# A change to a kernel

A Trainium2 kernel in raw Bass. Each change is traced through the code before it is run; then its result is given, and at the end why.

## The inputs

From the reference program:

~~~python
D_MODEL = 1024
BATCH = 1
SEQ = 2048
DEPTH = 1
ATTN_HEADS = 8
ATTN_KV_HEADS = 2
ATTN_HEAD_DIM = 64
ATTN_GROUP = ATTN_HEADS // ATTN_KV_HEADS
WINDOW = 128
ATTN_BLOCK = 128
ROT_DIM = ATTN_HEAD_DIM // 4
ROPE_THETA = 500000.0
ATTN_Q_WIDTH = ATTN_HEADS * ATTN_HEAD_DIM
ATTN_KV_WIDTH = ATTN_KV_HEADS * ATTN_HEAD_DIM
DN_HEADS = 4
DN_KEY_DIM = 128
DN_VAL_DIM = 128
DN_CONV = 4
DN_CHUNK = 64
DN_K_WIDTH = DN_HEADS * DN_KEY_DIM
DN_V_WIDTH = DN_HEADS * DN_VAL_DIM
DN_CONV_DIM = 2 * DN_K_WIDTH + DN_V_WIDTH
MIX_WIDTH = ATTN_Q_WIDTH + DN_V_WIDTH
FFN_HIDDEN = ((-(-8 * D_MODEL // 3) + 255) // 256) * 256
NORM_EPS = 1e-6
IN_SPLIT_SIZES = (ATTN_Q_WIDTH, ATTN_KV_WIDTH, ATTN_KV_WIDTH, DN_CONV_DIM,
                  DN_HEADS, DN_HEADS, DN_V_WIDTH, D_MODEL, D_MODEL)
IN_WIDTH = sum(IN_SPLIT_SIZES)
kernel_name = "hybrid_swa_sink_gdn_swiglu_adaln"
F32 = jnp.float32
_drawn_inputs = setup_inputs
def setup_inputs(seed: int = 0) -> dict:
    key = jax.random.key(seed)
    ks = jax.random.split(key, 24)
    D = D_MODEL
    def nrm(k, shape, fan_in):
        return jax.random.normal(k, shape, F32) * (fan_in ** -0.5)
    def gain(k, shape):
        return 1.0 + 0.02 * jax.random.normal(k, shape, F32)
    x = jax.random.normal(ks[0], (BATCH, SEQ, D), F32)
    c = jax.random.normal(ks[1], (BATCH, D), F32)
    offset = jax.random.randint(ks[2], (BATCH, 1), 0, 4096, dtype=jnp.int32)
    positions = offset + jnp.arange(SEQ, dtype=jnp.int32)[None, :]
    dt = jnp.exp(jax.random.uniform(ks[13], (DEPTH, DN_HEADS), F32,
                                    jnp.log(0.001), jnp.log(0.1)))
    return {
        "x": x,
        "c": c,
        "positions": positions,
        "ada_w": nrm(ks[3], (DEPTH, D, 6 * D), D),
        "ada_b": 0.01 * jax.random.normal(ks[4], (DEPTH, 6 * D), F32),
        "norm1_g": gain(ks[5], (DEPTH, D)),
        "w_in": nrm(ks[6], (DEPTH, D, IN_WIDTH), D),
        "conv_w": nrm(ks[7], (DEPTH, DN_CONV, 1, DN_CONV_DIM), DN_CONV),
        "q_norm_g": gain(ks[8], (DEPTH, ATTN_HEAD_DIM)),
        "k_norm_g": gain(ks[9], (DEPTH, ATTN_HEAD_DIM)),
        "sinks": 0.5 * jax.random.normal(ks[10], (DEPTH, ATTN_HEADS), F32),
        "a_log": jnp.log(jax.random.uniform(ks[11], (DEPTH, DN_HEADS), F32, 1.0, 16.0)),
        "dt_bias": dt + jnp.log(-jnp.expm1(-dt)),
        "dn_norm_g": gain(ks[12], (DEPTH, DN_VAL_DIM)),
        "w_branch": nrm(ks[14], (DEPTH, MIX_WIDTH, D), ATTN_Q_WIDTH),
        "w_out": nrm(ks[15], (DEPTH, D, D), D),
        "norm2_g": gain(ks[16], (DEPTH, D)),
        "w_gate_up": nrm(ks[17], (DEPTH, D, 2 * FFN_HIDDEN), D),
        "w_down": nrm(ks[18], (DEPTH, FFN_HIDDEN, D), FFN_HIDDEN),
    }
def setup_inputs(seed=0):
    import zlib
    import numpy as np
    out = dict(_drawn_inputs(seed))
    spreads = {}
    factors = {'ada_b': 3.852,
     'norm1_g': 6.297,
     'q_norm_g': 36.043,
     'k_norm_g': 33.046,
     'sinks': 200.0,
     'dn_norm_g': 22.564,
     'norm2_g': 15.323}
    for name, (base, spread) in spreads.items():
        noise = np.random.default_rng([zlib.crc32(name.encode()), seed]).standard_normal(out[name].shape)
        drawn = base * np.exp(spread * noise) if base else spread * noise
        out[name] = __import__('jax').numpy.asarray(drawn.astype(out[name].dtype))
    for name, factor in factors.items():
        out[name] = (out[name] * factor).astype(out[name].dtype)
    return out
~~~

## The kernel

This version passes the check below. Parts that the changes do not touch are left out, as marked.

~~~python
import concourse.bass as bass
from concourse import mybir
import numpy as np
P = 128
D = 1024
SEQ = 2048
HEADS, KV_HEADS, HEAD_DIM = 8, 2, 64
GROUP = HEADS // KV_HEADS
ROT = HEAD_DIM // 4
THETA = 500000.0
DN_HEADS, DN_DIM, TAPS = 4, 128, 4
FFN = 2816
EPS = 1e-6
KD = D // P
BLK = 512
# ... lines 16 to 18 left out
ATW = QKW + KV_HEADS * HEAD_DIM
# ... lines 20 to 35 left out
U_AT = U_DN + DNT
U_Z = U_AT + 2 * (ATW // 256)
U_GATE = U_Z + 4
U_BRANCH = U_GATE + 2 * KD
# ... lines 40 to 46 left out
J_AT = J_DN + DNT
J_Z = J_AT + 2 * 3
J_GATE = J_Z + 4
J_BRANCH = J_GATE + 2 * KD
# ... lines 51 to 69 left out
def sequence():
    units, banks = [], []
    for b in range(NB):
# ... lines 73 to 76 left out
        units += [(U_Z + h, "bank") for h in range(DN_HEADS)]
        units += [(U_GATE + i, "bank") for i in range(2 * KD)] + [(U_BRANCH + i, "two banks") for i in range(KD)]
# ... lines 79 to 82 left out
def emptied(b, j, who):
    return BANKS[:b * J_PER + j].count(who)
# ... lines 85 to 114 left out
N_GATE = len(GATE_ORDER)
DOWN_PRODUCTS = (1, 2, 6, 5, 7, 3, 4)
# ... lines 117 to 136 left out
def sum_tasks():
    first = (2, 3, 10, 11, 12, 13, 14, 5) + tuple(range(15, N_GATE))
    order = [(GATE_ORDER[n][0], {2: "c11", 3: "c12", 7: "c22", 4: "hid"}[GATE_ORDER[n][1]])
             for n in first if GATE_ORDER[n][1] in (2, 3, 7, 4)]
# ... lines 141 to 143 left out
    def __init__(self, sem, per, before=0):
        self.sem, self.per, self.before = sem, per, before
    def at(self, b, n):
        return b * self.per + (self.before + n)
def layer_program(nc, x, cond, pos, ada_w, ada_bc, g1, g2, qkg, sinks, a_log, dt_bias, conv_w,
# ... lines 149 to 164 left out
    h_hi, o = at("h_hi", [P, KD, BLK], fp32r, zone1)
    h_lo, top[0] = at("h_lo", [P, KD, BLK], fp32r, o)
# ... lines 167 to 369 left out
    def sig(name, per, before=0):
# ... lines 371 to 432 left out
    parked = [sig(f"parked{k}", 128) for k in range(2)]
# ... lines 434 to 488 left out
    with nc.Block() as block:
        @block.sync
        def _(sp):
# ... lines 492 to 575 left out
            for b in range(NB):
                for u in range(U_PER):
                    if u in (U_Z + 2, U_GATE, U_GATE + 2, U_GATE + 4):
                        park(b, (u - U_Z - 2) // 2)
                    if u == U_GATE + 4:
                        gather(b)
                    if u == U_GATE + 11:
                        write_images(b)
                    if u == U_GATE + 6:
# ... lines 585 to 588 left out
                    if u == U_GATE + 12:
# ... lines 590 to 675 left out
                def load_residual(k):
                    side, first = ((0, 0), (1, 0), (1, 4), (0, 4))[k]
                    part = slice(first, first + 4)
# ... lines 679 to 717 left out
        def _(pool):
# ... lines 719 to 733 left out
            def keep(ap, pattern, base, mult, op=ALU.is_ge):
                pool.affine_select(out=ap, in_=ap, compare_op=op, fill=0.0, base=base, pattern=pattern,
# ... lines 736 to 818 left out
        def _(act):
# ... lines 820 to 830 left out
            def split(b, u):
                s = slot(b, u)
                if b * U_PER + u >= NB * U_PER:
                    return
                act.wait_ge(w_loaded[s], 16 * ((b * U_PER + u) // RING + 1))
                unit_used(b, u - RING)
                if b == 2 and u < RING:
                    act.wait_ge(p_used.sem, p_used.at(0, (229, 231, 227)[u]))
                act.activation(w_hi[s][:, :], w_raw[s][:, :], ACT.Copy).then_inc(w_high.sem, 1)
# ... lines 840 to 847 left out
            def norm_high(which, k):
                mod, source = (1, xs[:, k, :]) if which in (2, 6) else (0, nf[:, k % 2, :])
                act.wait_ge(n_scaled.sem, n_scaled.at(which, k + 1))
                act.activation(h_hi[:, k, :], source, ACT.Identity, bias=mod_b[:, mod, k:k + 1]).then_inc(n_high.sem, 1)
# ... lines 852 to 924 left out
            def store_quarter(b, k):
                be = b // 2
                side, first, done = ((0, 0, 8), (1, 0, 24), (1, 4, 20), (0, 4, 28))[k]
                for c in range(2):
                    part = slice(first + 2 * c, first + 2 * c + 2)
# ... lines 930 to 952 left out
            split(0, 0)
            act.wait_ge(ada_read, 2)
            norm_high(N_OPEN, 0)
            split(0, 1)
# ... lines 957 to 970 left out
            for b in range(NB):
                split(b, 2)
                channel_out(b, 0)
                split(b, 3)
# ... lines 975 to 979 left out
                for c in range(DNT + 1):
# ... lines 981 to 985 left out
                    if 2 <= c < DNT:
                        split(b, c + 2)
# ... lines 988 to 1016 left out
                def z_out(h):
                    act.wait_ge(full.sem, full.at(b, J_Z + h + 1))
                    act.activation(z_act[:, h, :], bank(J_Z + h), ACT.Silu).then_inc(a_evac, 1)
# ... lines 1020 to 1031 left out
                        last = act.activation(st_kd[t % 2][:, h, :], m(1)[:, h, :], ACT.Copy, scale=g_ed[:, t, h:h + 1])
                    last.then_inc(kd_ready.sem, 1)
                def key_decays(t):
                    act.wait_ge(masked.sem, masked.at(b, t + 1))
                    for h in range(DN_HEADS):
                        last = act.activation(t_dT[:, h, :], m(3)[:, h, :], ACT.Exp, bias=g_ngc[:, t, h:h + 1])
                    last.then_inc(decays.sem, 1)
                split(b, U_AT + 2)
                features(0)
                split(b, U_AT + 3)
                token_out(0)
                split(b, U_AT + 4)
                key_decays(0)
                features(1)
                split(b, U_AT + 5)
                token_out(1)
                split(b, U_Z)
                key_decays(1)
                features(2)
                split(b, U_Z + 1)
                token_out(2)
                split(b, U_Z + 2)
                act.drain()
                squares(0)
                key_decays(2)
                z_out(0)
                features(3)
                split(b, U_Z + 3)
                z_out(1)
# ... lines 1061 to 1068 stand in the diff
                    act.activation(kT[t % 2][:, :], m(1)[:, 0, :], ACT.Copy).then_inc(qT_ready.sem, 1)
                def own_scores(t, g):
                    act.wait_ge(scores.sem, scores.at(b, 2 * t + g + 1))
                    act.activation(by_parity(sc[:, 4 * g:4 * g + 4, 0:P]), halves(0), ACT.Copy).then_inc(own_copied.sem, 1)
                def exponentials(t, g):
                    act.wait_ge(maxed.sem, maxed.at(b, 2 * t + g + 1))
                    for h in range(4 * g, 4 * g + 4):
                        last = act.activation(sc[:, h, :], sc[:, h, :], ACT.Exp, bias=a_mx[:, h:h + 1],
                                              accum_out=a_sm[:, h:h + 1])
                    last.then_inc(exped.sem, 1)
                def normalise(t, g):
                    act.wait_ge(summed.sem, summed.at(b, 2 * t + g + 1))
                    for h in range(4 * g, 4 * g + 4):
                        last = act.activation(sc[:, h, 0:P], sc[:, h, 0:P], ACT.Copy, scale=a_sm[:, h:h + 1])
                    last.then_inc(probs_ready.sem, 1)
                def begin_inverse():
                    act.wait_ge(f_ready.sem, f_ready.at(b, NT))
                    flat = inv_c[:, :, :].rearrange("p r c -> p (r c)")
                    act.activation(inv_c[:, :, :], ones[0:NBASE * NC, 0:BASE].unsqueeze(1).to_broadcast([NBASE * NC, BASE, BASE]),
                                   ACT.Copy, scale=0.0)
                    act.drain()
                    act.activation(flat[:, 0:BASE * BASE:BASE + 1], ones[0:NBASE * NC, 0:BASE], ACT.Copy).then_inc(begun.sem, 1)
                def end_inverse():
                    act.wait_ge(inverted.sem, inverted.at(b, 1))
                    act.activation(nt_c[:, :, :], inv_c[:, :, :].rearrange("p r c -> p c r"), ACT.Copy
                                   ).then_inc(transposed.sem, 1)
                def attention_out(t):
                    act.wait_ge(attn_out.sem, attn_out.at(b, t + 1))
                    act.activation(oT[:, 0:4, t * P:t * P + P], m(0), ACT.Copy).then_inc(attn_saved.sem, 1)
                def gate_out(i):
                    act.wait_ge(full.sem, full.at(b, J_GATE + i + 1))
                    act.activation(gates[:, i, :], bank(J_GATE + i), ACT.Copy).then_inc(a_evac, 1)
                def keep_x(t):
                    act.wait_ge(x_prod.sem, x_prod.at(b, t + 1))
                    act.activation(block_of(lc_x, 1, 0, BASE), block_of(chain(t), 1, 0, BASE), ACT.Copy)
                    act.activation(block_of(lc_x, 3, 2, BASE), block_of(chain(t), 3, 2, BASE), ACT.Copy
                                   ).then_inc(x_ready.sem, 1)
                def keep_x2(t):
                    act.wait_ge(x2_prod.sem, x2_prod.at(b, t + 1))
                    act.activation(block_of(lc_x, 1, 0, 64), block_of(chain(t), 1, 0, 64), ACT.Copy).then_inc(x2_ready.sem, 1)
                def new_values(t):
                    act.wait_ge(z_prod.sem, z_prod.at(b, t + 1))
                    for h in range(DN_HEADS):
                        last = act.activation(lc_v[:, h, :], m(2)[:, h, :], ACT.Copy, scale=g_br[:, t, h:h + 1])
                    last.then_inc(v_ready.sem, 1)
                def out_squares(t):
# ... lines 1115 to 1121 stand in the diff
                    keep_qk(t)
                    if t == 0:
                        begin_inverse()
# ... lines 1125 to 1130 stand in the diff
                    squares(t + 1)
                    exponentials(t, 1)
                    normalise(t, 1)
                    split_gate(g + 2)
                    gate_out(g + 1)
                    if t == 1:
                        end_inverse()
                    split_gate(g + 3)
                    gate_out(g + 2)
                    attention_out(t)
                    gate_out(g + 3)
                act.wait_ge(at_ssq.sem, at_ssq.at(b, 3))
                squares(3)
                for t in (2, 3):
                    g, c = 4 + 2 * t, t - 2
                    split_gate(g)
                    keep_qk(t)
                    keep_x(c)
                    own_scores(t, 0)
                    gate_out(g)
                    keep_x2(c)
                    own_scores(t, 1)
                    for half in range(2):
                        exponentials(t, half)
                    normalise(t, 0)
                    new_values(c)
                    normalise(t, 1)
                    split_gate(g + 1)
                    out_squares(c)
                    gate_out(g + 1)
                    attention_out(t)
                split_gate(12)
                keep_x(2)
                keep_x2(2)
                gate_out(12)
                keep_x(3)
                new_values(2)
                split_gate(13)
                out_squares(2)
                keep_x2(3)
                act.activation(oA_hi[:, :, :], oT[:, 0:4, :], ACT.Copy).then_inc(oT_high.sem, 1)
                gate_out(13)
                split_gate(14)
                new_values(3)
# ... lines 1175 to 1180 stand in the diff
                act.activation(oD_hi[:, :, :], oT[:, 4:8, :], ACT.Copy).then_inc(oT_high.sem, 1)
                for i in range(KD + 1):
                    if i < KD:
                        split(b, U_BRANCH + i + 2)
                        act.activation(gates[:, 2 * i:2 * i + 2, :], gates[:, 2 * i:2 * i + 2, :], ACT.Sigmoid
                                       ).then_inc(gate_open.sem, 1)
                    if i:
                        act.wait_ge(mg_full.sem, mg_full.at(b, i))
                        act.activation(mg_hi[:, i - 1, :], br_m[(i - 1) % 2][:, :], ACT.Copy).then_inc(mg_high.sem, 1)
                    for k in SQUARE_AT.get(i, ()):
                        if k == 0:
                            act.wait_ge(x_loaded, 16 + 64 * ((1, 2, 4, 5)[b]))
                        norm_squares(N_NEXT[b], k, xs[:, k, :])
                split(b, U_OUT + 2)
                for i in range(8):
                    if b % 2:
                        act.wait_ge(x1_out.sem, x1_out.at(b, i + 1))
                        norm_squares(N_OUT[b], i, x1[:, i, :])
                    if i % 2:
                        park_tiles(b, i // 2)
                    if i < 5 or (b % 2 == 0 and i < 7):
                        split(b, U_OUT + i + 3)
                    elif b % 2 and i == 5:
                        high(b, 0)
                    elif b % 2 and i == 6:
                        high(b, 1)
                        high(b, 2)
                    for k in SCALE_AT.get(i, ()):
# ... lines 1209 to 1270 left out
                if b < LAST:
                    split(b + 1, 0)
                    split(b + 1, 1)
                store_quarter(b, 3)
        @block.vector
        def _(dve):
# ... lines 1277 to 1304 left out
            def split(b, u):
                s = slot(b, u)
                if b * U_PER + u >= NB * U_PER:
                    return
                dve.wait_ge(w_high.sem, b * U_PER + (u + 1))
                dve.tensor_tensor(w_lo[s][:, :], w_raw[s][:, :], w_hi[s][:, :].bitcast(fp32), ALU.subtract
                                  ).then_inc(w_ready.sem, 1)
# ... lines 1312 to 1327 left out
            def norm_low(which, k):
                mod, source = (1, xs[:, k, :]) if which in (2, 6) else (0, nf[:, k % 2, :])
                dve.wait_ge(n_high.sem, n_high.at(rank_of(which), k + 1))
                dve.scalar_tensor_tensor(h_lo[:, k, :], source, mod_b[:, mod, k:k + 1], h_hi[:, k, :].bitcast(fp32),
# ... lines 1332 to 1378 left out
            split(0, 0)
            first_low(0)
            first_scale(1)
            split(0, 1)
# ... lines 1383 to 1479 left out
            def add_down(be, p):
                first = 4 * DOWN_PRODUCTS.index(p)
# ... lines 1482 to 1554 left out
            for b in range(NB):
# ... lines 1556 to 1597 left out
                split(b, 2)
# ... lines 1599 to 1602 left out
                for c in range(DNT):
                    if c >= 2:
                        split(b, c + 2)
                    elif c == 1:
                        split(b, 3)
# ... lines 1608 to 1648 left out
                                      ).then_inc(vr_ready.sem, 1)
                def key_products(t):
                    dve.drain()
                    dve.wait_ge(gram.sem, gram.at(b, t + 1))
                    dve.wait_ge(decays.sem, decays.at(b, t + 1))
                    for h in range(DN_HEADS):
                        dve.scalar_tensor_tensor(st_nt[t % 2][:, h, :], m(0)[:, h, :], g_nbr[:, t, h:h + 1], t_dT[:, h, :],
                                                 ALU.mult, ALU.mult)
                    dve.tensor_tensor(st_at[t % 2][:, :, :], m(1), t_dT[:, :, :], ALU.mult).then_inc(f_ready.sem, 1)
                    q_cols = qkv[:, 0:4, HALO + t * P:HALO + t * P + P]
                    dve.tensor_tensor(q_cols, q_cols, t_E[:, :, :], ALU.mult).then_inc(q_decayed.sem, 1)
                dve.wait_ge(gc_high.sem, gc_high.at(b, 1))
                dve.tensor_tensor(gc_diag[32:GCK, :, :], gc_full[32:GCK, :, :], gc_diag[32:GCK, :, :].bitcast(fp32), ALU.subtract
                                  ).then_inc(gc_ready.sem, 1)
                split(b, U_AT + 2)
                dve.wait_ge(g_all.sem, g_all.at(b, 1))
                dve.tensor_scalar(g_negc[:, :, :], g_egc[:, :, :], -1.0, None, ALU.mult)
                if b < 2:
                    ada_sums(4 + 4 * b)
                key_norms(0)
                for t in range(NT):
                    split(b, U_AT + 2 * t + 3)
                    split(b, U_AT + 2 * t + 4)
                    key_products(t)
                    if b < 2:
                        modulation(4 + 4 * b + t)
                    if t < NT - 1:
                        if b < 2:
                            ada_sums(5 + 4 * b + t)
# ... lines 1678 to 1684 stand in the diff
                def max_scores(t, g):
                    wait_alone(dve, own_copied, own_copied.at(b, 2 * t + g + 1))
                    older = halves(1)
                    if t == 0 and b == 0:
                        if g:
                            dve.drain()
                        dve.tensor_scalar(by_parity(prev_sc[:, :, :]), older, neg_first[:, 0:1], None, ALU.add)
                        dve.drain()
                        older = by_parity(prev_sc[:, :, :])
                    dve.copy_predicated(out=by_parity(sc[:, 4 * g:4 * g + 4, 0:P]),
                                        mask=m_prev[:, :].unsqueeze(1).unsqueeze(1).to_broadcast([P, 2, 2, P]),
                                        data=older)
                    dve.drain()
                    dve.tensor_reduce(a_mx[:, 4 * g:4 * g + 4], sc[:, 4 * g:4 * g + 4, :], AX.X, ALU.max)
                    dve.drain()
                    dve.tensor_scalar(a_mx[:, 4 * g:4 * g + 4], a_mx[:, 4 * g:4 * g + 4], -1.0, None, ALU.mult
                                      ).then_inc(maxed.sem, 1)
                def split_probs(t, g):
                    dve.wait_ge(probs_turned.sem, probs_turned.at(b, 2 * t + g + 1))
                    dve.tensor_tensor(pT[g][0][:, :, :], m(g), each_head(tri[:, :]), ALU.mult)
                    dve.tensor_tensor(pT[g][1][:, :, :], m(g), each_head(gtm[:, :]), ALU.mult).then_inc(probsT_ready.sem, 1)
                def sweep(c):
                    n, w = BASE - 1 - c, c + 1
                    step = tmp_c[:, 0:n * w].rearrange("p (r c) -> p r c", c=w)
                    dve.drain()
                    dve.tensor_tensor(step, nt_c[:, c, c + 1:BASE].unsqueeze(2).to_broadcast([NBASE * NC, n, w]),
                                      inv_c[:, c:c + 1, 0:w].to_broadcast([NBASE * NC, n, w]), ALU.mult)
                    dve.drain()
                    return dve.tensor_tensor(inv_c[:, c + 1:BASE, 0:w], inv_c[:, c + 1:BASE, 0:w], step, ALU.add)
                def sweeps(first, count):
                    for c in range(first, first + count):
                        last = sweep(c)
                    if first + count == BASE - 1:
# ... lines 1718 to 1722 left out
                    last.then_inc(t_merged.sem, 1)
                def residual(t):
                    dve.wait_ge(ks_prod.sem, ks_prod.at(b, t + 1))
                    dve.wait_ge(vr_loaded.sem, vr_loaded.at(b, 16 * (t + 1)))
                    for h in range(DN_HEADS):
                        last = dve.scalar_tensor_tensor(lc_r[:, h, :], m(2)[:, h, :], g_negc[:, t, h:h + 1], lc_r[:, h, :],
                                                        ALU.mult, ALU.add)
                    last.then_inc(r_ready.sem, 1)
                def merge_u(t):
                    dve.wait_ge(up_prod.sem, up_prod.at(b, t + 1))
                    dve.tensor_copy(block_of(lc_u[t % 2], 0, 1, 64), block_of(chain(t), 0, 1, 64)).then_inc(u_merged.sem, 1)
                def update_state(t):
                    dve.wait_ge(kv_prod.sem, kv_prod.at(b, t + 1))
                    for h in range(DN_HEADS):
                        last = dve.scalar_tensor_tensor(state[:, h, :], state[:, h, :], g_dl[:, t, h:h + 1], m(2)[:, h, :],
                                                        ALU.mult, ALU.add)
                    last.then_inc(s_ready.sem, 1)
                def out_mean(t):
                    dve.wait_ge(o_sq.sem, o_sq.at(b, t + 1))
                    dve.tensor_reduce(o_ss[:, :], lc_v[:, :, :], AX.X, ALU.add)
                    dve.drain()
                    dve.scalar_tensor_tensor(o_ss[:, :], o_ss[:, :], 1.0 / DN_DIM, g_qe[:, t, :], ALU.mult, ALU.add
                                             ).then_inc(o_ssq.sem, 1)
                def out_gated(t):
                    dve.wait_ge(o_rstd.sem, o_rstd.at(b, t + 1))
                    dve.tensor_tensor(t_o[:, :, :], m(3), over_heads(o_rs[:, :]), ALU.mult).then_inc(o_ready.sem, 1)
                def delta_out(t):
                    dve.wait_ge(o_turned.sem, o_turned.at(b, t + 1))
# ... lines 1751 to 1757 stand in the diff
                    if t == 0:
                        split_gate(g)
                    sink_column()
                    max_scores(t, 0)
                    if t:
                        split_gate(g)
                    if t == 0:
                        dve.wait_ge(begun.sem, begun.at(b, 1))
                        dve.wait_ge(gathered.sem, gathered.at(b, 16 * NBASE))
                    sweeps(first, n0)
                    if t == 0:
                        split_gate(g + 1)
                    max_scores(t, 1)
                    if t:
                        split_gate(g + 1)
                    prepare(b, t + 1, 0)
                    sweeps(first + n0, n1)
                    if t:
                        split_gate(g + 2)
                        sweeps(first + n0 + n1, n2)
                    for half in range(2):
                        split_probs(t, half)
                    if t == 0:
                        split_gate(g + 2)
                    for step in range(1, 5):
                        prepare(b, t + 1, step)
                    split_gate(g + 3)
                    if t == 0:
                        sweeps(first + n0 + n1, n2)
                    first += n0 + n1 + n2
                for t in (2, 3):
                    g, c = 4 + 2 * t, t - 2
                    split_gate(g)
# ... lines 1791 to 1799 left out
                    if c:
                        out_gated(c - 1)
                    max_scores(t, 1)
                    merge_u(c)
                    if c:
                        delta_out(c - 1)
                    for half in range(2):
                        split_probs(t, half)
                    split_gate(g + 1)
                    update_state(c)
                    out_mean(c)
                split_gate(12)
                merge_t(2)
                residual(2)
                out_gated(1)
                merge_u(2)
                delta_out(1)
                merge_t(3)
                split_gate(13)
                update_state(2)
                out_mean(2)
                merge_u(3)
                residual(3)
                out_gated(2)
                dve.wait_ge(oT_high.sem, oT_high.at(b, 1))
                dve.tensor_tensor(oA_lo[:, :, :], oT[:, 0:4, :], oA_hi[:, :, :].bitcast(fp32), ALU.subtract
                                  ).then_inc(oT_ready.sem, 1)
                split_gate(14)
                delta_out(2)
# ... lines 1829 to 1834 stand in the diff
                dve.wait_ge(oT_high.sem, oT_high.at(b, 2))
                dve.tensor_tensor(oD_lo[:, :, :], oT[:, 4:8, :], oD_hi[:, :, :].bitcast(fp32), ALU.subtract
                                  ).then_inc(oT_ready.sem, 1)
                for i in range(KD + 1):
                    if i < KD:
                        split(b, U_BRANCH + i + 2)
                        j = J_BRANCH + 2 * i
                        dve.drain()
                        dve.wait_ge(full.sem, full.at(b, j + 2))
                        dve.wait_ge(gate_open.sem, gate_open.at(b, i + 1))
                        dve.tensor_tensor(br_a[:, :], bank(j), gates[:, 2 * i, :], ALU.mult)
                        dve.tensor_tensor(br_d[:, :], bank(j + 1), gates[:, 2 * i + 1, :], ALU.mult).then_inc(v_evac, 2)
                        dve.drain()
                        dve.tensor_tensor(br_m[i % 2][:, :], br_a[:, :], br_d[:, :], ALU.add).then_inc(mg_full.sem, 1)
                    if i:
                        dve.wait_ge(mg_high.sem, mg_high.at(b, i))
                        dve.tensor_tensor(mg_lo[:, i - 1, :], br_m[(i - 1) % 2][:, :], mg_hi[:, i - 1, :].bitcast(fp32),
                                          ALU.subtract).then_inc(mg_ready.sem, 1)
                    for k in SQUARE_AT.get(i - 1, ()):
                        if k:
                            norm_add(N_NEXT[b], k)
                def add_tile(j, i):
                    dve.wait_ge(full.sem, full.at(b, j + 1))
                    last = dve.scalar_tensor_tensor(x1[:, i, :], bank(j), mod_g[:, 0, i:i + 1], x1[:, i, :],
                                                    ALU.mult, ALU.add)
                    last.then_inc(v_evac, 1)
                    dve.drain().then_inc(x1_out.sem, 1)
                waiting = []
                split(b, U_OUT + 2)
                dve.wait_ge(x1_loaded.sem, x1_loaded.at(b, 16))
                for i in range(KD):
# ... lines 1866 to 1876 left out
                    if i < 5 or (b % 2 == 0 and i < 7):
                        split(b, U_OUT + i + 3)
# ... lines 1879 to 1968 left out
                if b < LAST:
                    split(b + 1, 0)
                for k in range(seen, N_STEPS):
                    after_step(b, k)
                if b < LAST:
                    split(b + 1, 1)
        @block.tensor
        def _(pe):
# ... lines 1977 to 2017 left out
            def keep_warm(j, count):
                for _ in range(count):
# ... lines 2020 to 2044 left out
            def by_feature(b, u, j, hi, lo, kk=range(KD), first=0, count=None):
                s, n = slot(b, u), 3 * len(kk)
                count = n if count is None else count
                if first == 0:
                    pe.wait_ge(w_ready.sem, w_ready.at(b, u + 1))
                    free_bank(b, j)
                for i in range(first, first + count):
                    k, part = kk[i // 3], i % 3
                    w = (w_lo if part == 2 else w_hi)[s][:, k * P:k * P + P]
                    r = (lo if part == 1 else hi)[:, k, :]
                    last = pe.matmul(bank(j), w, r, start=(i == 0), stop=(i == n - 1))
                return last
# ... lines 2057 to 2065 left out
            def by_token(b, u, j, half, hi, lo, kn=4, between=None):
# ... lines 2067 to 2071 left out
                for t in range(NT):
                    if t == 2 and between is not None:
                        between()
                    for k in range(kn):
                        for part in range(3):
                            l = (lo if part == 1 else hi)[:, half * kn + k, t * P:t * P + P]
                            w = (w_lo if part == 2 else w_hi)[s][:, k * 256:k * 256 + 256]
                            first = half == 0 and k == 0 and part == 0 and t % 2 == 0
                            final = half == 1 and k == kn - 1 and part == 2
                            last = pe.matmul(pair(j)[:, t, :], l, w, start=first, stop=final, skip_group_check=True)
# ... lines 2082 to 2087 left out
            def product(out, k, tile, hi, lo, c, first, last):
                for part in range(3):
                    w = (fw_lo if part == 2 else fw_hi)[k][:, c * P:c * P + P]
                    done = pe.matmul(out, w, (lo if part == 1 else hi)[:, tile, :] if tile is not None else (lo if part == 1 else hi),
                                     start=(first and part == 0), stop=(last and part == 2), skip_group_check=True)
# ... lines 2093 to 2109 left out
            def gate_product(b, n, k):
# ... lines 2111 to 2118 left out
                hi, lo, first = {1: (h_hi, h_lo, 0), 2: (h_hi, h_lo, 4), 3: (b22_hi, b22_lo, 0), 4: (t4_hi, t4_lo, 0),
                                 5: (t1_hi, t1_lo, 0), 6: (t2_hi, t2_lo, 0), 7: (t3_hi, t3_lo, 0)}[p]
                done = product(bank_of(i, p), part_slot(b, n), first + k, hi, lo, k, k == 0 and p in (1, 2, 5), k == 3)
# ... lines 2122 to 2130 left out
            for b in range(NB):
                def feature_pair(u, j, hi, lo, kk, ready, steps=1):
                    for k in kk:
                        ready(k)
                        for s in range(2):
                            last = by_feature(b, u + s, j + s * steps, hi, lo, kk, first=3 * k, count=3)
                            if k == kk[-1]:
                                last.then_inc(full.sem, 1 if s else steps)
                def feature_unit(u, j, hi, lo, steps=1):
                    by_feature(b, u, j, hi, lo).then_inc(full.sem, steps)
                if b == 0:
                    for k in range(KD):
# ... lines 2143 to 2151 left out
                        for c in range(2):
                            last = by_feature(b, U_DN + c, c, h_hi, h_lo, first=3 * k, count=3)
                            if k == KD - 1:
                                last.then_inc(full.sem, 1)
                else:
                    ready = rank_of((N_OPEN, 1, N_DOWN, 5)[b])
                    pe.wait_ge(n_ready.sem, n_ready.at(ready, 4))
                    by_feature(b, U_DN, 0, h_hi, h_lo, count=12)
                    pe.wait_ge(n_ready.sem, n_ready.at(ready, KD))
                    by_feature(b, U_DN, 0, h_hi, h_lo, first=12, count=12).then_inc(full.sem, 1)
                    by_feature(b, U_DN + 1, 1, h_hi, h_lo).then_inc(full.sem, 1)
                by_group(b, J_BOTH, h_hi, h_lo).then_inc(full.sem, 2)
                for c in range(2, DNT):
                    feature_unit(U_DN + c, j_dn(c), h_hi, h_lo)
# ... lines 2166 to 2177 left out
                def token_half(u, j, half, between=None):
                    last = by_token(b, u + half, j, half, h_hi, h_lo, between=between)
# ... lines 2180 to 2201 left out
                    last.then_inc(tok_turned.sem, 1)
                def key_grams(t):
                    pe.wait_ge(kd_ready.sem, kd_ready.at(b, t + 1))
                    pe.matmul(m(3), ident_r[:, :], each_head(above[:, :]), start=False, stop=True, skip_group_check=True
                              ).then_inc(masked.sem, 1)
                    for h in range(4):
                        pe.matmul(m(0)[:, h, :], dn_cols(4 + h, t), dn_cols(4 + h, t), start=True, stop=True)
                    for h in range(4):
                        last = pe.matmul(m(1)[:, h, :], dn_cols(4 + h, t), dn_cols(h, t), start=True, stop=True)
                    last.then_inc(gram.sem, 1)
                def modulation_product(t):
                    if b < 2:
                        pe.wait_ge(vr_ready.sem, vr_ready.at(b, t + 1))
                        ada_product(4 + 4 * b + t)
                def z_unit(h):
                    feature_unit(U_Z + h, J_Z + h, h_hi, h_lo)
                token_half(U_AT, J_AT, 0)
                for t in range(NT):
                    u, j = U_AT + 2 * t, J_AT + 2 * t
                    turn_features(t)
                    if t < 3:
                        token_half(u, j, 1)
                    else:
                        z_unit(1)
                    key_grams(t)
                    if t:
                        modulation_product(t)
                    if t < 2:
# ... lines 2230 to 2243 stand in the diff
                        count -= n
                def turn_attention(t):
                    if t:
                        pe.wait_ge(attn_saved.sem, attn_saved.at(b, t))
                    else:
                        pe.wait_ge(f_ready.sem, f_ready.at(b, NT))
                    turn_qk(b, t)
                def score(t, g):
                    if g:
                        pe.wait_ge(maxed.sem, maxed.at(b, 2 * t + 1))
                    else:
                        pe.wait_ge(qT_ready.sem, qT_ready.at(b, t + 1))
                    for old, keys in enumerate((kT[t % 2], kT[(t + 1) % 2])):
                        for a in range(2):
                            for parity in range(2):
                                rows = slice(64 * parity, 64 * parity + 64)
                                last = pe.matmul(m(parity)[:, 2 * old + a, :], qT[rows, 2 * g + a, :], keys[rows, :],
                                                 start=True, stop=True)
                    last.then_inc(scores.sem, 1)
                def turn_probs(t):
                    pe.wait_ge(maxed.sem, maxed.at(b, 2 * t + 2))
                    for g in range(2):
                        pe.wait_ge(probs_ready.sem, probs_ready.at(b, 2 * t + g + 1))
                        for h in range(4):
                            last = pe.transpose(m(g)[:, h, :], sc[:, 4 * g + h, 0:P], ident[:, :])
                        last.then_inc(probs_turned.sem, 1)
                def attend(t):
                    for g in range(2):
# ... lines 2272 to 2320 left out
                    pe.wait_ge(x2_ready.sem, x2_ready.at(b, t + 1))
                    each(block_of(chain(t), 0, 1, 64), lambda h: block_of(lc_x, 1, 0, 64)[:, h, :],
                         lambda h: block_of(lc_u[t % 2], 1, 1, 64)[:, h, :], up_prod)
                def solve(t):
                    pe.wait_ge(u_merged.sem, u_merged.at(b, t + 1))
                    pe.wait_ge(r_ready.sem, r_ready.at(b, t + 1))
                    each(m(2), lambda h: lc_u[t % 2][:, h, :], lambda h: lc_r[:, h, :], z_prod)
                def delta_products(t):
                    pe.wait_ge(v_ready.sem, v_ready.at(b, t + 1))
                    pe.wait_ge(ak_loaded.sem, ak_loaded.at(b, 32 * (t + 1)))
                    if t:
                        pe.wait_ge(dn_saved.sem, dn_saved.at(b, t))
                    for h in range(DN_HEADS):
                        pe.matmul(m(3)[:, h, :], dn_cols(h, t), state[:, h, :], start=True, stop=False)
                        pe.matmul(m(3)[:, h, :], lc_at[:, h, :], lc_v[:, h, :], start=False, stop=True)
                    each(m(2), lambda h: lc_kd[:, h, :], lambda h: lc_v[:, h, :], kv_prod)
                def turn_delta(t):
                    pe.wait_ge(o_ready.sem, o_ready.at(b, t + 1))
                    for h in range(DN_HEADS):
                        last = pe.transpose(m(3)[:, h, :], t_o[:, h, :], ident[:, :])
                    last.then_inc(o_turned.sem, 1)
                for t in range(2):
                    fill(12 if t == 0 else 6)
                    turn_attention(t)
                    fill(8)
                    score(t, 0)
                    fill(20)
                    score(t, 1)
                    fill(32)
# ... lines 2350 to 2367 stand in the diff
                    if c:
                        turn_delta(c - 1)
                    fill(5)
                    solve(c)
                    fill(10)
                    turn_probs(t)
                    delta_products(c)
                    fill(2)
                    attend(t)
                    fill(5)
                level_x(2)
                fill(4)
                level_y(2)
                keys_state(2)
                fill(7)
                level_x2(2)
                fill(6)
                level_u(2)
                turn_delta(1)
                fill(5)
                level_x(3)
                solve(2)
                fill(4)
                level_y(3)
                fill(6)
                delta_products(2)
                level_x2(3)
                fill(7)
                level_u(3)
                fill(5)
                keys_state(3)
                fill(8)
                solve(3)
# ... lines 2401 to 2407 stand in the diff
                    if side == 0:
                        pe.wait_ge(w_ready.sem, w_ready.at(b, u + 1))
                    if i == 0:
                        pe.wait_ge(oT_ready.sem, oT_ready.at(b, side + 1))
                    free_bank(b, j)
                    s = slot(b, u)
                    for k in range(4):
                        for part in range(3):
                            kk = 4 * side + k
                            w = (w_lo if part == 2 else w_hi)[s][:, kk * P:kk * P + P]
                            side_hi, side_lo = ((oA_hi, oA_lo), (oD_hi, oD_lo))[side]
                            r = (side_lo if part == 1 else side_hi)[:, k, :]
                            last = pe.matmul(bank(j), w, r, start=(k == 0 and part == 0), stop=(k == 3 and part == 2))
                    if side:
                        last.then_inc(full.sem, 2)
                branch(0, 0)
                branch(1, 0)
                branch(0, 1)
                branch(1, 1)
                for i in range(2, KD):
                    branch(i, 0)
                    branch(i, 1)
                def merged_ready(k):
                    pe.wait_ge(mg_ready.sem, mg_ready.at(b, k + 1))
                feature_pair(U_OUT, J_OUT, mg_hi, mg_lo, range(KD), merged_ready)
                norm_stat(N_NEXT[b])
                for i in range(2, KD):
                    if i == 3:
                        norm_spread(N_NEXT[b])
# ... lines 2437 to 2544 left out
~~~

## The check

Each version is built for the chip and then run in the instruction-level simulator with its race detector on. The run must end, and the outputs must be finite and agree with the reference within bounds. A version can fail by a data race, a semaphore race, a deadlock, NaN or inf, wrong values, a read of memory that it has not written, or a refusal by the build. The simulator fills memory that was never written with NaN and refuses most reads of bytes that still belong to an earlier tile.

## Change 1, to the kernel above

~~~diff
--- before.py
+++ after.py
@@ -1061,8 +1061,6 @@
                 split(b, U_GATE)
                 key_decays(3)
                 z_out(2)
-                split(b, U_GATE + 1)
-                z_out(3)
                 def keep_qk(t):
                     act.wait_ge(qk_turned.sem, qk_turned.at(b, t + 1))
                     act.activation(qT[:, :, :], m(0), ACT.Copy)
@@ -1115,7 +1113,7 @@
                     act.wait_ge(kv_prod.sem, kv_prod.at(b, t + 1))
                     act.activation(lc_v[:, :, :], m(3), ACT.Square).then_inc(o_sq.sem, 1)
                 def split_gate(g):
-                    split(b, U_GATE + g + 2)
+                    split(b, U_GATE + g + 1)
                 for t in range(2):
                     g = 4 * t
                     split_gate(g)
@@ -1125,6 +1123,8 @@
                     own_scores(t, 0)
                     split_gate(g + 1)
                     exponentials(t, 0)
+                    if t == 0:
+                        z_out(3)
                     own_scores(t, 1)
                     normalise(t, 0)
                     gate_out(g)
@@ -1175,6 +1175,7 @@
                 out_squares(3)
                 gate_out(14)
                 split_gate(15)
+                split_gate(16)
                 gate_out(15)
                 act.activation(v_prev[:, :], proj[:, NT - 1, QKW:ATW], ACT.Copy)
                 act.wait_ge(dn_saved.sem, dn_saved.at(b, NT))
@@ -1678,7 +1679,6 @@
                         key_norms(t + 1)
                 for step in range(5):
                     prepare(b, 0, step)
-                split(b, U_GATE + 1)
                 def sink_column():
                     dve.drain()
                     dve.tensor_copy(sc[:, :, P:P + 1], snk[:, :].unsqueeze(2))
@@ -1751,7 +1751,7 @@
                     dve.scalar_tensor_tensor(oT[:, 4:8, t * P:t * P + P], m(3), dng[:, 0:1], z_act[:, :, t * P:t * P + P],
                                              ALU.mult, ALU.mult).then_inc(dn_saved.sem, 1)
                 def split_gate(g):
-                    split(b, U_GATE + g + 2)
+                    split(b, U_GATE + g + 1)
                 first = 0
                 for t, (n0, n1, n2) in enumerate(((4, 5, 8), (4, 6, 4))):
                     g = 4 * t
@@ -1829,6 +1829,7 @@
                 update_state(3)
                 out_mean(3)
                 split_gate(15)
+                split_gate(16)
                 out_gated(3)
                 delta_out(3)
                 dve.memset(neg_first[:, :], 0.0)
@@ -2230,14 +2231,13 @@
                         token_half(u + 2, j + 2, 0, (lambda: modulation_product(0)) if t == 0 else None)
                     else:
                         z_unit(2 * t - 4)
-                z_unit(3)
                 left = [0]
                 def fill(count):
-                    count = min(count, 16 * 24 - left[0])
+                    count = min(count, 17 * 24 - left[0])
                     while count:
                         i, at_ = divmod(left[0], 24)
                         n = min(count, 24 - at_)
-                        last = by_feature(b, U_GATE + i, J_GATE + i, h_hi, h_lo, first=at_, count=n)
+                        last = by_feature(b, U_Z + 3 + i, J_Z + 3 + i, h_hi, h_lo, first=at_, count=n)
                         if at_ + n == 24:
                             last.then_inc(full.sem, 1)
                         left[0] += n
@@ -2350,18 +2350,22 @@
                     turn_probs(t)
                     fill(22 if t == 0 else 30)
                     attend(t)
-                    fill(111 * (t + 1) - left[0])
+                    fill(117 * (t + 1) - left[0])
                 for t in (2, 3):
                     c = t - 2
                     turn_attention(t)
+                    if c == 0:
+                        fill(8)
                     level_x(c)
                     fill(4)
                     level_y(c)
                     score(t, 0)
                     fill(6 if c == 0 else 0)
                     keys_state(c)
-                    fill(4 if c == 0 else 10)
+                    fill(6 if c == 0 else 10)
                     level_x2(c)
+                    if c == 0:
+                        fill(2)
                     score(t, 1)
                     fill(6)
                     level_u(c)
@@ -2401,7 +2405,7 @@
                 turn_delta(2)
                 fill(12)
                 delta_products(3)
-                fill(16 * 24)
+                fill(17 * 24)
                 turn_delta(3)
                 def branch(i, side):
                     u, j = U_BRANCH + i, J_BRANCH + 2 * i + side
~~~

### Trace

1. The hunks, in order.
 - ACT: `split(b, U_GATE + 1)` and `z_out(3)` leave the stretch before attention.
 - ACT `split_gate(g)` now names unit U_GATE+g+1 instead of U_GATE+g+2 (w_raw/w_hi slots, w_high).
 - ACT: `z_out(3)` now follows `exponentials(0, 0)` (z_act, bank(J_Z+3), a_evac).
 - ACT: a new `split_gate(16)` follows `split_gate(15)`.
 - DVE: `split(b, U_GATE + 1)` is removed, `split_gate` shifts the same way, and `split_gate(16)` is added (w_lo, w_ready).
 - PE: `z_unit(3)` is removed; `fill` now runs over 17 units from U_Z+3 and J_Z+3, limit 17*24 (full).
 - PE: the target 111*(t+1) becomes 117*(t+1). For c == 0 a fill(8) comes before level_x, fill(4) becomes fill(6), and a fill(2) comes before score(t, 1).
 - PE: the last fill becomes 17*24.

2. Unit and bank numbers. `U_GATE = U_Z + 4` and `J_GATE = J_Z + 4`, so fill index i=0 is z head 3 and i=1..16 are gates 0..15. The final `fill(17 * 24)` completes 408 matmuls. Each unit signals full once, as z_unit(3) did. J order is unchanged, and ACT evacuates z2, z3, gate 0 in that order, so the a_evac order is kept.

3. Split sequence. U_GATE is split before attention on ACT by `split(b, U_GATE)`. On DVE it is the t=3 trip of `split(b, U_AT + 2 * t + 4)`: ATW is 768, U_Z = U_AT+6, and U_AT+10 = U_GATE. Then split_gate(0..16) gives U_GATE+1..U_GATE+17. `U_BRANCH = U_GATE + 16`, so the last two are branch units 0 and 1, and the branch loop starts at U_BRANCH+2. No unit is skipped or doubled.

4. Does late z_out(3) block the first trip? PE runs fill(12), fill(8), score(0,0), fill(20), reaching 40 matmuls. That completes i=0 and leaves gate 0 at 16, which needs only U_Z+3 and U_GATE. ACT `split_gate(1)` needs unit U_Z+3 used, which happens at matmul 24. z_out(3) also needs that unit, and it is full. PE score(0,1) waits for maxed 1, which DVE gives after own_scores(0,0). Then fill(32) reaches 72, i=0..2, needing U_GATE+1; both engines split it with split_gate(0). gate_out(0) needs matmul 48, reached before turn_probs. No cycle is found here.

5. Rest of t=0. fill(22) gives 94, i=3, unit U_GATE+2, from split_gate(1). DVE issues that before max_scores(0,1). fill(117-94=23) gives 117, i=4, unit U_GATE+3, from split_gate(2). DVE issues that after split_probs, whose input turn_probs has already supplied. This closes.

6. Middle trip t=1. The running total is 123, 131, 151, 183, 213, then fill(234-213=21) gives 234. The highest index is 9, unit U_GATE+8, from split_gate(7), the last split of t=1. DVE reaches split_gate(7) after split_probs and prepare(2, ·). ACT reaches it before gate_out(6), which needs i=7, full at 192. This closes, with left = 234 on entering t=2.

7. How far may PE go in t=2 before it needs another split? ACT at t=2 has g=8: `split_gate(g)` splits U_GATE+9, fill index 10, covering matmuls 240..263. The next split on ACT is `split_gate(g + 1)`, U_GATE+10, index 11, first matmul number 264. Its place on ACT is after `new_values(c)` and `normalise(t, 1)`.

8. PE totals for c=0:
 - turn_attention(2), then the new fill(8): 242.
 - level_x(0), fill(4): 246.
 - level_y(0), score(2,0), fill(6): 252.
 - keys_state(0), fill(6): 258.
 - level_x2(0), new fill(2): 260.
 - score(2,1), fill(6): target 266.

 In that last fill, divmod(260, 24) is (10, 20), so four matmuls finish index 10. The loop goes on with count 2 at index 11, first=0. `by_feature` then executes `pe.wait_ge(w_ready.sem, w_ready.at(b, u + 1))` for u = U_Z+14 = U_GATE+10.

9. Can w_ready reach that count meanwhile? Only DVE `split` is printed as raising it, after `dve.wait_ge(w_high.sem, b * U_PER + (u + 1))`, and w_high rises in ACT's split of the same unit. ACT must first pass `new_values(0)`, whose `act.wait_ge(z_prod.sem, z_prod.at(b, t + 1))` is met by PE `solve(0)`. On the PE stream solve(0) comes after this fill(6), level_u(0) and fill(5). The stalled wait stands in front of them all.

10. Is there a second path on DVE? DVE's own split_gate(9) follows `merge_u(0)`, which waits for up_prod from level_u(0), also behind the stalled fill. So DVE cannot reach the split either. The cycle is: PE waits for w_ready of U_GATE+10, DVE waits for up_prod, ACT waits for z_prod, and both of the last two come from PE instructions behind the wait.

11. Does the same count come out clean in the passing kernel? There left is 222 on entering t=2, and the totals are 226, 232, 236, 242, 247, 257. split_gate(8) split U_GATE+10 there, so matmuls below 264 were allowed. 257 stays under the bound, so the method agrees with that kernel. In the new version the shift by one unit adds 24 to the stream index and 24 to the bound's unit, so 264 remains the bound while the totals rise.

12. Remaining places. The last weight splits and the branch loop are in order, as step 3 shows. The bodies of the load loop, gather and write_images are left out, so their waits cannot be followed; the cycle above does not depend on them. No new operand shape or memory appears.

13. Forecast: the matmul total before level_u(0) goes to 266 against an available 264, in block 0, on every schedule. PE, ACT and DVE then wait on each other for ever. No data fault appears in the printed lines before that point, so a deadlock is met first.

Verdict before the run: it deadlocks (chance of passing: 4 in 100).

### Result

The version deadlocked.

~~~text
DeadlockException: Deadlock detected!
simulate(): machine quiescent with 36 timeline(s) still parked — deadlock:
  core 0 I-14884: parked on SemWait { wait: SyncWait { sync_type: semaphore, id: 104, ant_name: Some("w_ready"), wait_mode: sem_ge_imm, wait_value: Some(36), wait_reg: None }, receive_overhead_ns: 12 }
  core 0 I-1958: parked on SemWait { wait: SyncWait { sync_type: semaphore, id: 196, ant_name: Some("o_ssq"), wait_mode: sem_ge_imm, wait_value: Some(1), wait_reg: None }, receive_overhead_ns: 35 }
  core 0 I-2539: parked on SemWait { wait: SyncWait { sync_type: semaphore, id: 191, ant_name: Some("z_prod"), wait_mode: sem_ge_imm, wait_value: Some(1), wait_reg: None }, receive_overhead_ns: 8 }
[cut]
~~~

## Trying a fix

Steps 8 to 10 found it: `w_ready` is PE's park, `z_prod` 1 is ACT's in `new_values(0)`; the list is cut. DVE's `split_gate(9)` also follows `split_probs`, so 264 binds until `turn_probs(2)`, where 234 plus 47 makes 281. Starting at 216 gives 263.

~~~diff
--- before.py
+++ after.py
@@ -2351,5 +2351,5 @@
                     fill(22 if t == 0 else 30)
                     attend(t)
-                    fill(117 * (t + 1) - left[0])
+                    fill(108 * (t + 1) - left[0])
                 for t in (2, 3):
                     c = t - 2
~~~

With 108, totals are 263 at `turn_probs(2)` and 305 at `turn_probs(3)`, within 264 and 312. Lower totals risk starving `gate_out`: 122 covers 120 before `score(1, 0)`, 248 covers 240, 270 covers 264 before `turn_attention(3)`, 290 covers 288 before `level_u(1)`, and 338 covers 336 before `level_y(3)`. These narrow margins hold; the left-out load loop and bank waits remain the main risk. Chance of passing: 77 in 100.

The patched version passed the check.

The run confirms that 108 in place of 117 ends the deadlock; it tests neither the 264 bound nor each `gate_out` margin alone, and the patched version was not run on a chip. It cures the fault and keeps every added fill. Given up are 18 filler matmuls before the `t in (2, 3)` loop, left to later fills. Cutting the c == 0 fills from 47 to between 27 and 30 is another place, which was not run.

## Why change 1 failed

The rule comes from the code: a wait must not stand before the instructions its producer needs. Before the change the fills ahead of `turn_probs(2)` ended at 257, so PE gave ACT and DVE all they awaited before their next split. Tying the parked count to U_GATE+10 is likely: the counter's base is not printed. A chip would hang too, since the semaphore cycle is in the program.

The trace in hindsight. The forecast was right. Steps 7 to 10 decided it. ACT parked in `new_values(0)` is past `own_scores(2, 1)`, so PE had issued `score(2, 1)`. This supports step 4's and step 6's finding that no cycle comes earlier. The bound reaches further than step 9 takes it, up to `turn_probs(2)`, so trimming the stalled fill(6) alone would not have been enough.

Step 11 is false in "24 to the bound's unit": the unit made by `split_gate(8)` goes down by one, from U_GATE+10 to U_GATE+9. The bound of 264 still stands, because the filler index gained one.

Step 4's unit reuse for `split_gate(1)` rested on RING, which is left out. The 338 against 336 before `level_y(3)` in the try rests on the waits of `level_y`, whose lines are left out too.

To carry over. When filler matmuls are moved or renumbered against weight splits, total them up to each PE instruction that ACT or DVE awaits before its next split, and compare with the units already split at that point.
